# A change to a kernel

A Trainium2 kernel in Tile. Each change is traced through the code before it is run; then its result is given, and at the end why.

## The inputs

From the reference program:

~~~python
D_MODEL = 1024
BATCH = 1
SEQ = 256
DEPTH = 2
GRID_W = 64
CTX_LEN = 256
D_MIX = D_MODEL
NA_HEADS = 8
NA_HEAD_DIM = 64
NA_WIDTH = NA_HEADS * NA_HEAD_DIM
NA_KR = 8
NA_KC = 16
DN_HEAD_DIM = 128
DN_WIDTH = D_MIX - NA_WIDTH
DN_HEADS = DN_WIDTH // DN_HEAD_DIM
DN_CONV = 5
DN_CHUNK = 64
ROPE_THETA = 10000.0
D_FF_DENSE = 2816
N_EXPERTS = 8
TOP_K = 2
D_FF_EXPERT = 3584
N_DENSE = (DEPTH + 1) // 2
N_MOE = DEPTH // 2
DEEPNORM_ALPHA = (2.0 * DEPTH) ** 0.25
DEEPNORM_BETA = (8.0 * DEPTH) ** -0.25
P_IN = 3 * NA_WIDTH + 4 * DN_WIDTH + 4 * DN_HEADS
LN_EPS = 1e-5
RMS_EPS = 1e-6
kernel_name = 'hybrid_natten_gdn_moe_diffusion_block'
_drawn_inputs = setup_inputs
def setup_inputs(seed: int = 0) -> dict:
    key = jax.random.key(seed)
    ks = jax.random.split(key, 32)
    f32 = jnp.float32
    D = D_MODEL
    def nrm(k, shape, s):
        return jax.random.normal(k, shape, f32) * s
    dt = jnp.exp(jax.random.uniform(ks[9], (DEPTH, 2, DN_HEADS), f32, math.log(1e-3), math.log(1e-1)))
    return {
        'x': nrm(ks[0], (BATCH, SEQ, D), 1.0),
        'c': nrm(ks[1], (BATCH, D), 1.0),
        'ctx': nrm(ks[2], (BATCH, CTX_LEN, D), 1.0),
        'c_ctx': nrm(ks[3], (D,), 1.0),
        'w_mod': nrm(ks[4], (DEPTH, D, 6 * D), 0.5 * D ** -0.5),
        'b_mod': nrm(ks[5], (DEPTH, 6 * D), 0.02),
        'w_in': nrm(ks[6], (DEPTH, D, P_IN), D ** -0.5),
        'dn_conv_w': nrm(ks[7], (DEPTH, DN_CONV, 3 * DN_WIDTH), DN_CONV ** -0.5),
        'dn_a_log': jnp.log(jax.random.uniform(ks[8], (DEPTH, 2, DN_HEADS), f32, 1.0, 16.0)),
        'dn_dt_bias': dt + jnp.log(-jnp.expm1(-dt)),
        'dn_norm_g': 1.0 + nrm(ks[10], (DEPTH, DN_HEAD_DIM), 0.02),
        'na_rpb': nrm(ks[11], (DEPTH, NA_HEADS, 2 * NA_KR - 1, 2 * NA_KC - 1), 0.1),
        'na_out_g': 1.0 + nrm(ks[12], (DEPTH, NA_WIDTH), 0.02),
        'w_out': nrm(ks[13], (DEPTH, D_MIX, D), DEEPNORM_BETA * D_MIX ** -0.5),
        'ln1_g': 1.0 + nrm(ks[14], (DEPTH, D), 0.02),
        'ln1_b': nrm(ks[15], (DEPTH, D), 0.02),
        'ln2_g': 1.0 + nrm(ks[16], (DEPTH, D), 0.02),
        'ln2_b': nrm(ks[17], (DEPTH, D), 0.02),
        'ffn_w_gate': nrm(ks[18], (N_DENSE, D, D_FF_DENSE), D ** -0.5),
        'ffn_w_up': nrm(ks[19], (N_DENSE, D, D_FF_DENSE), D ** -0.5),
        'ffn_w_down': nrm(ks[20], (N_DENSE, D_FF_DENSE, D), DEEPNORM_BETA * D_FF_DENSE ** -0.5),
        'moe_router': nrm(ks[21], (N_MOE, D, N_EXPERTS), D ** -0.5),
        'moe_w_gate': nrm(ks[22], (N_MOE, N_EXPERTS, D, D_FF_EXPERT), D ** -0.5),
        'moe_w_up': nrm(ks[23], (N_MOE, N_EXPERTS, D, D_FF_EXPERT), D ** -0.5),
        'moe_w_down': nrm(ks[24], (N_MOE, N_EXPERTS, D_FF_EXPERT, D), DEEPNORM_BETA * D_FF_EXPERT ** -0.5),
    }
def setup_inputs(seed=0):
    import zlib
    import numpy as np
    out = dict(_drawn_inputs(seed))
    spreads = {}
    factors = {'b_mod': 3.564, 'dn_a_log': 4.161, 'dn_norm_g': 44.786, 'na_rpb': 8.0, 'na_out_g': 26.511}
    for name, (base, spread) in spreads.items():
        noise = np.random.default_rng([zlib.crc32(name.encode()), seed]).standard_normal(out[name].shape)
        drawn = base * np.exp(spread * noise) if base else spread * noise
        out[name] = __import__('jax').numpy.asarray(drawn.astype(out[name].dtype))
    for name, factor in factors.items():
        out[name] = (out[name] * factor).astype(out[name].dtype)
    return out
~~~

## The kernel

This version passes the check below. Parts that the changes do not touch are left out, as marked.

~~~python
import math
from contextlib import ExitStack
import numpy as np
import concourse.bass as bass
import concourse.tile as tile
from concourse import bacc, mybir
F32 = mybir.dt.float32
F32R = mybir.dt.float32r
I32 = mybir.dt.int32
AF = mybir.ActivationFunctionType
ALU = mybir.AluOpType
AX = mybir.AxisListType
PSUM = bass.MemoryType.PSUM
DRAM = bass.MemoryType.DRAM
P = 128
D = 1024
KD = D // P
FF = 2816
NFF = FF // P
FE = 3584
NE = 8
ALPHA = 4.0 ** 0.25
LN_EPS = 1e-5
RMS_EPS = 1e-6
NEG = -1e30
def run(*gens):
    gens = list(gens)
    while gens:
        gens = [g for g in gens if next(g, gens) is None]
TURNS = ((0, 0, 7), (3, 0, 7), (1, 0, 4), (4, 0, 7), (1, 4, 7), (5, 0, 7), (2, 0, 4), (6, 0, 7), (2, 4, 7), (7, 0, 7))
ALL = tuple(getattr(mybir.EngineType, n) for n in ("PE", "DVE", "Activation", "Pool", "SP"))
# ... lines 32 to 44 stand in the diff
        ]
    def pool(self, stack, name, bufs=1, side=None, space=None):
        kw = dict(name=name, bufs=bufs, reuse_waits="tile")
        if side:
            kw["side"] = side
        if space is not None:
            kw = dict(name=name, bufs=bufs, space=space)
        return stack.enter_context(self.tc.tile_pool(**kw))
    def mm(self, *a, **k):
        self.nc.tensor.matmul(*a, **k)
    def mm3(self, ps, ah, al, bh, bl, start, stop):
        self.mm(ps, ah, bl, start=start, stop=False)
        self.mm(ps, ah, bh, start=False, stop=False)
        self.mm(ps, al, bh, start=False, stop=stop)
    def split(self, hi, lo, src, eng=None, both=False):
        eng.tensor_copy(hi, src) if both else self.nc.scalar.copy(hi, src)
        (eng or self.nc.vector).tensor_tensor(lo, src, hi.bitcast(F32), ALU.subtract)
    def load(self, src):
        if self.early:
            return self.early.pop(0)
        self.nload += 1
        t = self.slots[self.nload % len(self.slots)] if self.slots else self.raw.tile([P, 2048], F32, name="raw", tag="raw")
        self.nc.sync.dma_start(t[:, 0 : src.shape[-1]], src)
        return t
    def wsplit(self, r, w=2048, eng=(None, None), both=False):
        for j in range((w + 1023) // 1024):
            n = min(1024, w - 1024 * j)
            self.nws += 1
            t = self.wslots[self.nws % 4] if self.wslots else self.wsp.tile([P, 2, 1024], F32R, name="ws", tag="ws")
            self.split(t[:, 0, 0:n], t[:, 1, 0:n], r[:, j * 1024 : j * 1024 + n], eng[j], both)
            yield t[:, 0], t[:, 1]
    def big(self, shape=(P, 512), dt=F32, name="big"):
        return self.pb.tile(list(shape), dt, name=name, tag="b")
    def s2(self, shape, dt=F32, name="s2"):
        return self.pt.tile(list(shape), dt, name=name, tag="t")
    def inp(self, shape, name):
        return self.big(shape, name=name)
    def tmp(self, name):
        return self.pd.tile([P, 4, P], F32, name=name, tag="d")
# ... lines 84 to 89 stand in the diff
        kw = dict(bufs=dict(m=1, g=3).get(tag, 2))
        return self.ps.tile(list(shape), F32, name=name, tag=tag, **kw)
    def run(self):
        nc, tc, I = self.nc, self.tc, self.I
        with ExitStack() as top:
            self.const = c = self.pool(top, "const")
            self.dram = top.enter_context(tc.tile_pool(name="scr", bufs=1, space=DRAM))
            self.cst = c.tile([P, 5, P], F32, name="cst")
            self.st = self.pool(top, "st", bufs=4)
# ... lines 99 to 102 left out
            early = self.pool(pre, "early")
# ... lines 104 to 119 left out
            self.mhalf = c.tile([P, 16], F32, name="mhalf")
# ... lines 121 to 128 left out
            self.x1_d = self.dram.tile([4, P, D], F32, name="x1d")
            self.x2_d = self.dram.tile([4, P, D], F32, name="x2d")
            self.mod_queue = [(0, n) for n in range(4, 12)] + [(1, n) for n in range(12)]
            with pre:
# ... lines 133 to 138 left out
                X = self.xtiles()
                xt = [[self.big(name="xt") for _ in range(2)] for i in range(4)]
                nc.gpsimd.dma_start(self.rope, I["rope"])
                steps = [self.xpose_mod(*self.mod_cols(0, 0, w), w, xt[2 * w : 2 * w + 2], X) for w in range(2)]
# ... lines 143 to 160 left out
        for half in range(2):
# ... lines 162 to 182 left out
        sm = self.s2([P, 4, 2], name="msum")
# ... lines 184 to 223 left out
    def mixer(self, l, X, tail, keep=None):
        nc, tc, I = self.nc, self.tc, self.I
        last = l == 1
        NT = 2 if last else 4
        with ExitStack() as mx:
# ... lines 229 to 379 left out
            NP = [four(4, f"NP{d}") for d in range(2)]
# ... lines 381 to 450 left out
            def stream():
                kas = (s for p in (8, 9) for s in fill_pair(p))
                qas = (s for p in (6, 7) for s in fill_pair(p))
                vas = [fill_tok(0, ch, 4) for ch in range(2)]
                if last:
                    yield from one(kas)
                    yield from one(kas)
                    yield from zipped(heads(2), [one(kas), one(kas)] + vas)
                    yield from zipped(heads(0), [one(qas) for _ in range(4)])
                    done["q"] = True
                    yield from attention()
                    yield from z()
                else:
                    yield from one(kas)
                    yield from one(kas)
                    yield from zipped(heads(2), [one(kas), one(kas), fill_tok(1, 0, NT), fill_tok(1, 1, NT)])
                    yield from zipped(heads(0), vas)
                    done["q"] = True
                    yield from qas
                    yield from attention()
# ... lines 471 to 568 left out
                x1 = self.pool(keep, "x1", side="right").tile([P, 2, D], F32, name="x1")
# ... lines 570 to 574 left out
            S, V = {}, {}
# ... lines 576 to 629 left out
        V[d, i] = [None, S0]
# ... lines 631 to 650 left out
        V[d, i][0] = vn
# ... lines 652 to 751 left out
                st = self.st.tile([P, 4], F32, name="st", tag="st")
# ... lines 753 to 826 left out
        yield from self.merged(4, [flat(t) for t in o], gain, ms)
    def row(self, l, c, w, alloc):
        ts = []
        for hf in range(2):
            ps = self.pst("tp", name="rowps")
            for j in range(4):
                col = self.mods[l][:, c + 4 * hf + j, w : w + 1].broadcast_to([P, P])
                self.mm(ps[:, j * P : (j + 1) * P], col, self.ident, start=True, stop=True)
            t = alloc(hf)
            self.nc.scalar.copy(t, ps)
            ts.append(t)
        return ts
    def merge_out(self, l, w, ms, xs, gr, tags=("acc", "g")):
        st = [self.st.tile([P, 2, 6], F32, name="bst", tag="bst") for i in range(2)]
        tok = lambda i, k: [t[:, i * P : (i + 1) * P] for t in ms[k]]
        for hf in range(2):
# ... lines 843 to 859 left out
        st = [self.st.tile([P, 2, 6], F32, name="bst", tag="bst") for i in range(2)]
        tok = lambda i, k: [t[:, i * P : (i + 1) * P] for t in ms[k]]
        ws = [[], []]
# ... lines 863 to 871 left out
        for hf in range(2):
# ... lines 873 to 880 left out
    def residual(self, x, y, g, alpha, st=None):
# ... lines 882 to 887 left out
    def rows(self, src, tl, alloc=None):
# ... lines 889 to 896 left out
        mv = self.st.tile([P, 2], F32, name="mv", tag="mv")
# ... lines 898 to 903 left out
        mv = self.row_stats(st)
# ... lines 905 to 909 left out
        gb = []
# ... lines 911 to 919 left out
        ts = xs[0:2]
# ... lines 921 to 926 left out
        gb = self.ln_rows(l, which)
# ... lines 928 to 934 left out
    def ffn(self, X, tail):
        nc, I = self.nc, self.I
        m = self.mods[0]
        for half in range(2):
            H = []
            for f in range(11):
# ... lines 941 to 944 left out
                    H.append([tile(f"H{b}") for b in "hl"])
# ... lines 946 to 953 left out
                if half == 0 and f == 0:
                    hls = list(hls)
# ... lines 956 to 965 left out
                sg = self.s2([P, 512], name="sg")
# ... lines 967 to 975 left out
            for w in (None,) if half == 0 else (1, 0):
                tl = range(4) if w is None else (2 * w, 2 * w + 1)
                if w is not None:
                    st = [self.st.tile([P, 2, 6], F32, name="bst", tag="bst") for i in range(2)]
                    steps = self.norm_mod(0, 1, w, [xs[i] for i in tl] + [st], 1, 0, X2, self.x2_d if w == 0 else None)
# ... lines 981 to 997 left out
                if w == 1:
                    self.mod_next(12)
                    run(steps)
        return X2, steps
    def moe(self, x1, ab):
        nc, tc, I = self.nc, self.tc, self.I
        v = nc.vector
        with ExitStack() as st:
            F = self.pool(st, "e")
            F2 = self.pool(st, "e2", bufs=2)
            raw2 = [self.pool(st, f"raw{j}") for j in range(3, NS)]
# ... lines 1009 to 1015 stand in the diff
            nc.sync.dma_start(iota, I["iota"])
            r = [p.tile([P, 2048], F32, name="raw", tag="raw") for p in [self.raw] * 3 + raw2]
            self.slots = [r[3], r[-1], r[-2], r[1], r[2], r[0], *r[-3:3:-1]]
            self.wslots = [p.tile([P, 2, 1024], F32R, name="ws", tag="ws") for p in [self.wsp] * 2 + [wsp2] * 2]
            self.nload, self.nws = 0, 0
            early = self.load_ahead(0)
            gb = [[F2.tile([P, 512], F32, name="gb", tag=t) for hf in range(2)] for t in ("hh", "hl")]
            for j, hf in np.ndindex(2, 2):
                nc.sync.dma_start(gb[j][hf], I["ln"][j, 1:2, 512 * hf : 512 * hf + 512].broadcast_to([P, 512]))
            hT = F.tile([P, KD, 256], F32, name="hT", tag="x")
# ... lines 1026 to 1032 stand in the diff
            lg = F.tile([P, 2, NE], F32, name="lg")
            for i in range(2):
                with tc.high_priority(offset=0 if i else tc.cur_priority - self.mark):
                    tok = slice(i * P, (i + 1) * P)
                    for hf in range(2):
                        pt = self.pst("tp", (P, 4, P), name="xps")
                        for c in range(4):
                            nc.tensor.transpose(pt[:, c], x1[:, i, 512 * hf + c * P : 512 * hf + (c + 1) * P], self.ident)
                        for c in range(4):
# ... lines 1042 to 1062 left out
            V = F.tile([P, 8, NE], F32, name="V")
            pos, sel, gate = (V[:, 2 * j : 2 * j + 2] for j in (1, 2, 3))
            sm = F.tile([P, 2, 4], F32, name="sm")
            v.tensor_tensor(t3, lj, le, ALU.is_equal)
            v.tensor_tensor(t3, t3, before.unsqueeze(1).broadcast_to([P, 2, NE, NE]), ALU.mult)
            v.tensor_tensor(t4, lj, le, ALU.is_gt)
            v.tensor_add(t3, t3, t4)
            v.tensor_reduce(gate, t3, AX.X, ALU.add)
            v.tensor_scalar(sel, gate, 1.5, None, ALU.is_lt)
            pp = self.pst("e", (P, 3, NE), name="pp")
            self.mm(pp[:, 2], self.ones, sel[:, 0], start=True, stop=False)
            self.mm(pp[:, 2], self.ones, sel[:, 1], start=False, stop=True)
# ... lines 1075 to 1089 stand in the diff
            def places(e, oh, part=0):
                for i in range(2):
                    pe, se = pos[part][:, i, e : e + 1], sel[:, i, e : e + 1]
                    v.tensor_scalar(oh[:, i], iota[:, 0:P], pe, se, ALU.is_equal, ALU.mult)
            def pick(e, part=0, oh=None):
                if oh is None:
                    oh = F2.tile([P, 2, P], F32, name="oh", tag="oh", bufs=1)
                    places(e, oh, part)
                for q in range(4):
                    gp = self.pst("e", (P, 2, P), name="gp")
                    for c in range(2):
                        k = 2 * q + c
                        for i in range(2):
                            self.mm(gp[:, c], ht[:, i, k * P : (k + 1) * P], oh[:, i], start=i == 0, stop=i == 1)
# ... lines 1104 to 1112 stand in the diff
                    ye[j] = yh, yl
                for i in range(2):
# ... lines 1115 to 1129 stand in the diff
            for t in self.wslots:
                nc.gpsimd.tensor_copy(t[:, 0, 0:1], gate[:, 1, 0:1])
            split = [list(self.wsplit(r, eng=[None, nc.gpsimd])) for r in early[0:2]]
            v.tensor_tensor(gate, gate, sel, ALU.mult)
            v.tensor_reduce(sm[:, :, 1:2], gate, AX.X, ALU.add)
            v.reciprocal(sm[:, :, 2:3], sm[:, :, 1:2])
            v.tensor_tensor(gate, gate, sm[:, :, 2:3].broadcast_to([P, 2, NE]), ALU.mult)
            key = F.tile([P, NE], F32, name="key")
            rank = F.tile([P, NE], F32, name="rank")
            turn = F.tile([P, NE, NE], F32, name="turn")
# ... lines 1140 to 1153 left out
            full = [P, 8, NE, NE]
            v.tensor_tensor(t6, V.unsqueeze(2).broadcast_to(full), turn.unsqueeze(1).broadcast_to(full), ALU.mult)
            v.tensor_reduce(ordered, t6, AX.X, ALU.add)
            later = F.tile([P, 2, NE], F32, name="later")
            v.tensor_scalar(later, ordered[:, 2:4], -float(P), None, ALU.add)
            numbers = F.tile([P, 2, NE], I32, name="numbers")
            ways = F.tile([P, 2, NE], F32, name="ways")
            full = [P, NE, NV]
            v.tensor_tensor(above, steps.broadcast_to(full), ordered[:, 0].unsqueeze(2).broadcast_to(full), ALU.is_lt)
            v.tensor_reduce(ways[:, 0], above, AX.X, ALU.add)
# ... lines 1164 to 1248 stand in the diff
            return a[(TURNS[0][0], *at)]
        return a[(bass.ds(self.which[t], 1), *at)].rearrange("o p c -> (o p) c")
    def load_ahead(self, t):
        _, n0, n1 = TURNS[t]
        src = []
        for n in range(n0, n1 + 1):
# ... lines 1255 to 1276 stand in the diff
                if n == (n0 + n1) // 2:
                    spread()
# ... lines 1279 to 1309 stand in the diff
                pe, se = pos[0][:, i, e : e + 1], sel[:, i, e : e + 1]
                if b0:
                    nc.vector.tensor_scalar(og[:, 0, i], iota[:, 0:P], pe, se, ALU.is_equal, ALU.mult)
                for r in range(1, nr):
                    c0 = P * r + 256 * (rem == 64)
                    pr = pos[b0 // P][:, i, e : e + 1]
                    nc.vector.tensor_scalar(og[:, r, i], iota[:, c0 : c0 + P], pr, se, ALU.is_equal, ALU.mult)
            for r in range(0 if b0 else 1, nr):
# ... lines 1318 to 1324 stand in the diff
            first, last = k == 0, k == n - 1
            if rem == 32:
                g, first, last = g + 2 * (k % 2), k < 2, k >= n - 2
            self.mm(out[g * rem : (g + 1) * rem], x, w, start=first, stop=last, tile_position=(0, g * rem))
        def gateup(k0, parts):
            if k0 == 0:
                for w in range(0 if b0 else 2, 3 if rem else 2):
                    acc[w] = self.pst("e", name="ga")
            for w, (r, hl) in enumerate(parts if b0 else ()):
                for q in range(2):
                    k, s = k0 + q, slice(512 * q, 512 * q + 512)
                    x = [t[:, k] for t in xe]
                    self.mm3(acc[w], *x, hl[0][:, s], hl[1][:, s], k == 0, k == KD - 1)
            if rem:
                wait.append((k0, parts))
                if not b0 or k0 % 4:
                    for k0, parts in wait:
                        for q in range(2):
                            for w, (r, hl) in enumerate(parts):
                                side(acc[2], w, k0 + q, KD, xr[:, k0 + q], r[:, 512 * q : 512 * q + 512])
                    wait.clear()
        def act():
            hh = hl = hr = None
            if b0:
                hh = F2.tile([P, 4, P], F32R, name="hh", tag="hh")
                hl = F2.tile([P, 4, P], F32R, name="hl", tag="hl")
                sg = F2.tile([P, 512], F32, name="sg", tag="sg")
                nc.scalar.activation(sg, acc[0], AF.Silu)
                nc.vector.tensor_tensor(sg, sg, acc[1], ALU.mult)
                tp = self.pst("tp", (P, 4, P), name="htp")
# ... lines 1355 to 1357 left out
            if rem:
                sr = F2.tile([P, 512], F32, name="sr", tag="sr")
                up = slice(rem, 2 * rem)
                if rem == 64:
                    nc.scalar.activation(sr[up], acc[2][0:64], AF.Silu)
                    nc.vector.tensor_tensor(sr[up], sr[up], acc[2][up], ALU.mult)
                else:
                    both = F2.tile([64, 512], F32, name="both", tag="sg")
                    nc.scalar.copy(both, acc[2][64:128])
                    nc.vector.tensor_tensor(both, both, acc[2][0:64], ALU.add)
                    nc.scalar.activation(sr[up], both[0:32], AF.Silu)
                    nc.vector.tensor_tensor(sr[up], sr[up], both[up], ALU.mult)
# ... lines 1370 to 1376 stand in the diff
        def down(hid, k, part):
            r, hl = part
            for j in range(2 if b0 else 0):
                c = slice(512 * j, 512 * j + 512)
                h = [t[:, k % 4] for t in hid[0:2]]
                self.mm3(y[j], *h, hl[0][:, c], hl[1][:, c], k == 4 * n0, k == 4 * n1 - 1)
            if rem:
                held.append((k, r))
                if k % 2:
                    for kk, r in held:
# ... lines 1387 to 1393 stand in the diff
    cos, sin = np.zeros((256, 128), np.float32), np.zeros((256, 128), np.float32)
    for f, pos in enumerate((t // 64, t % 64)):
        ang = pos.astype(np.float32)[:, None] * inv
        cf, sf = np.cos(ang).astype(np.float32), np.sin(ang).astype(np.float32)
        cos[:, 64 * f : 64 * f + 32] = cf
        cos[:, 64 * f + 32 : 64 * f + 64] = cf
        sin[:, 64 * f : 64 * f + 32] = -sf
        sin[:, 64 * f + 32 : 64 * f + 64] = sf
    r = np.stack([cos, sin]).reshape(2, 2, P, 128)
    return np.ascontiguousarray(r.transpose(2, 0, 1, 3))
def layout(i):
    ca = np.ascontiguousarray
    a = {}
    j = np.arange(P)
    tri = lambda m: m.astype(np.float32)
# ... lines 1409 to 1439 left out
    gd = np.broadcast_to(i["dn_norm_g"][:, None], (2, 4, P))
    a["gain"] = ca(np.stack([gn, gd], 1).transpose(0, 3, 1, 2))
    a["w_out"] = ca(i["w_out"].reshape(2, 2, 4, P, 2, 512).transpose(0, 4, 1, 3, 2, 5)).reshape(2, 2, 2, P, 2048)
    lnT = np.stack([i["ln1_g"], i["ln1_b"], i["ln2_g"], i["ln2_b"]])
    a["lnT"] = ca(lnT.reshape(4, 2, KD, P).transpose(3, 0, 1, 2))
    a["ln"] = ca(np.stack([i["ln1_g"], i["ln1_b"], i["ln2_g"], i["ln2_b"]]))
    gu = np.stack([i["ffn_w_gate"][0], i["ffn_w_up"][0]]).reshape(2, KD, P, NFF, P)
    a["w_gu"] = ca(gu.transpose(3, 2, 0, 1, 4)).reshape(NFF, P, 2048)
    a["w_dn"] = ca(i["ffn_w_down"][0].reshape(2, 11, P, 2, 512).transpose(0, 3, 2, 1, 4)).reshape(2, 2, P, 11 * 512)
# ... lines 1449 to 1456 stand in the diff
    a["m_gu"] = ca(mg.transpose(0, 5, 1, 2, 4, 3, 6)).reshape(NE, 7, 2, 2, P, 2048)
    a["m_dn"] = ca(i["moe_w_down"][0].reshape(NE, 14, 2, P, D).transpose(0, 1, 3, 2, 4)).reshape(NE, 14, P, 2048)
    a["ad"] = ca(np.broadcast_to(ad[:, None], (2, P, 2, 8)))
    return a
def kernel(**inputs):
    from concourse.bass_utils import run_bass_kernel_spmd
    i = {k: np.asarray(v) for k, v in inputs.items()}
    arrays = layout(i)
    nc = bacc.Bacc("TRN2", target_bir_lowering=False, num_devices=1)
# ... lines 1466 to 1475 left out
~~~

## The check

Each version is built for the chip and then run in the instruction-level simulator with its race detector on. The run must end, and the outputs must be finite and agree with the reference within bounds. A version can fail by a data race, a semaphore race, a deadlock, NaN or inf, wrong values, a read of memory that it has not written, or a refusal by the build. The simulator fills memory that was never written with NaN and refuses most reads of bytes that still belong to an earlier tile. Tile gives a tile its slot at its first write; tiles of one tag take their slots in the order in which the code first writes them, while other ready work may be reordered; a deadlock over slots is found when the kernel is built.

## Change 1, to the kernel above

~~~diff
--- before.py
+++ after.py
@@ -32,13 +32,16 @@
 NS = 13
 STEPS = (32, 64, 128, 160, 192)
 NV = len(STEPS)
+USUAL = (2, 4, 3, 1, 1, 0, 0, 0)
+MANY, FEW = (0, 1, 2), (3, 4, 5, 6, 7)
+LEAD = 10
 ORDER = ((2, 0, 3, 4, 5, 1), (4, 0, 1, 2, 5, 3), (3, 0, 1, 2, 5, 4), (1, 2, 3, 4, 0), (1, 2, 0), *[(0, 2, 1)] * 3)
 WAYS = ((0, 32), (0, 64), (P, 0), (P, 32), (P, 64))
 class Kern:
     def __init__(self, tc, I, out):
         self.tc, self.nc, self.I, self.out = tc, tc.nc, I, out
         self.nload, self.nws, self.ne = 0, 0, 0
-        self.early, self.slots, self.wslots, self.first = [], [], [], None
+        self.early, self.slots, self.wslots, self.first, self.tp = [], [], [], None, None
         self.plan = [
             dict(k=[0, 0, 1, 0], tri=[1, 0, 1, 0], sub=[2, 2, 1, 2, 2, 2, 3, 2], pre=0, per=1.75),
             dict(k=[0, 0, 1, 1], tri=[1, 1, 0, 0], sub=[1, 1, 0, 1, 0, 0, 0, 0], pre=2, per=1.3),
@@ -84,6 +87,8 @@
     def ch(self, name="ch"):
         return self.pc.tile([P, 4, P], F32, name=name, tag="c")
     def pst(self, tag, shape=(P, 512), name="ps"):
+        if tag == "tp" and self.tp is not None:
+            return self.tp[:, 0 : math.prod(shape[1:])].rearrange("p (a b) -> p a b", b=shape[-1]) if len(shape) > 2 else self.tp[:, 0 : shape[1]]
         if tag == "e":
             self.ne += 1
             tag = ("acc", "acc", "m")[self.ne % 3]
@@ -1009,7 +1014,7 @@
             wsp2 = self.pool(st, "wsp2", bufs=2)
             rt = F.tile([P, KD, NE], F32, name="rt")
             nc.sync.dma_start(rt, I["router"])
-            cons = F.tile([P, NE + 4, NE], F32, name="cons")
+            cons = F.tile([P, NE + 6, NE], F32, name="cons")
             nc.sync.dma_start(cons, I["cons"])
             before = cons[:, 0:NE]
             iota = F.tile([P, 640], F32, name="iota")
@@ -1026,7 +1031,7 @@
             xe = F.tile([P, 2, KD, P], F32R, name="xe", tag="x")
             xe = [xe[:, j] for j in range(2)]
             ht = F.tile([P, 2, D], F32, name="ht")
-            gy = F.tile([P, 2, 512], F32, name="gy")
+            gyd = self.dram.tile([P, 2, 512], F32, name="gyd")
             lpT = self.pst("e", (NE, 256), name="lpT")
             lgT = F.tile([NE, 256], F32, name="lgT")
             lp = self.pst("e", (P, 2, NE), name="lp")
@@ -1075,15 +1080,20 @@
             self.mm(pp[:, 0], self.stri[1], sel[:, 0], start=True, stop=True)
             self.mm(pp[:, 1], self.stri[1], sel[:, 1], start=True, stop=False)
             self.mm(pp[:, 1], self.ones, sel[:, 0], start=False, stop=True)
+            v.tensor_copy(V[:, 0], pp[:, 2])
+            v.tensor_copy(pos, pp[:, 0:2])
             cnt = F.tile([P, 1], I32, name="cnt")
             steps = cons[:, NE + 2, 0:NV].unsqueeze(1)
             above = F.tile([P, NE, NV], F32, name="above")
-            v.tensor_tensor(above[:, 0:1], steps, pp[:, 2, 0:1].unsqueeze(2).broadcast_to([P, 1, NV]), ALU.is_lt)
-            v.tensor_reduce(sm[:, 0, 3:4], above[:, 0], AX.X, ALU.add)
+            full = [P, NE, NV]
+            v.tensor_tensor(above, steps.broadcast_to(full), V[:, 0].unsqueeze(2).broadcast_to(full), ALU.is_lt)
+            over = F.tile([P, 2, NV], F32, name="over")
+            v.tensor_reduce(over[:, 1].unsqueeze(2), above[:, 1:NE].rearrange("p e s -> p s e"), AX.X, ALU.add)
+            v.tensor_copy(over[:, 0], above[:, 0])
+            v.tensor_tensor(over, over, cons[:, NE + 4 : NE + 6, 0:NV], ALU.is_gt)
+            v.tensor_reduce(sm[:, 0, 3:4], over.rearrange("p w s -> p (w s)"), AX.X, ALU.max)
             v.tensor_copy(cnt, sm[:, 0, 3:4])
-            v.tensor_copy(pos, pp[:, 0:2])
-            v.tensor_copy(V[:, 0], pp[:, 2])
-            way = nc.values_load(cnt[0:1, 0:1], min_val=0, max_val=NV)
+            unusual = nc.values_load(cnt[0:1, 0:1], min_val=0, max_val=1)
             self.which = [0] * len(TURNS)
             base = np.cumsum([0] + [6 * (n1 - n0) for _, n0, n1 in TURNS]).tolist()
             pos = [pos, None]
@@ -1104,9 +1114,12 @@
                     self.split(*(t[:, 2 * q : 2 * q + 2] for t in xe), gp)
             Y = [self.pst("g", name=f"y{j}") for j in range(3)]
             ogT = F.tile([P, 3, 256], F32R, name="ogT")
-            def put_back(e):
-                ye = {}
+            ogF = F.tile([P, 2, 256], F32R, name="ogF")
+            def put_back(e, Y=Y, ogT=ogT, js=(2, 0, 1)):
+                ye, o0 = {}, int(0 not in js)
                 for j, tl, th in ((2, "sr", "og"), (0, "sg", "sr"), (1, "sg", "yh")):
+                    if j not in js:
+                        continue
                     yl = F2.tile([P, 512], F32R, name="yl", tag=tl)
                     yh = F2.tile([P, 512], F32R, name="yh", tag=th, bufs=2 if th == "sr" else 1)
                     self.split(yh, yl, Y[j])
@@ -1115,15 +1128,16 @@
                     tok = slice(i * P, i * P + P)
                     for hf in range(2):
                         sp = self.pst("tp", name="sp")
-                        for n, (o, y) in enumerate((o, y) for o, j in ((1 + hf, 2), (0, hf)) for y in ye[j]):
-                            self.mm(sp, ogT[:, o, tok], y, start=n == 0, stop=n == 3)
+                        parts = [(o, y) for o, j in ((1 + hf, 2), (0, hf)) if j in js for y in ye[j]]
+                        for n, (o, y) in enumerate(parts):
+                            self.mm(sp, ogT[:, o - o0, tok], y, start=n == 0, stop=n == len(parts) - 1)
                         ya = x1[:, i, 512 * hf : 512 * hf + 512]
                         v.scalar_tensor_tensor(ya, sp, gate[:, i, e : e + 1], ya, ALU.mult, ALU.add)
             pick(0)
-            for y in Y:
-                x = xe[1][:, 4:8].bitcast(F32)
-                v.tensor_scalar(y.rearrange("p (a b) -> p a b", a=4), x, 0.0, None, ALU.mult)
-            self.row(1, 40, 0, lambda hf: gy[:, hf])
+            gy = [F2.tile([P, 512], F32, name="gy", tag="sg") for hf in range(2)]
+            self.row(1, 40, 0, lambda hf: gy[hf])
+            for hf in range(2):
+                nc.gpsimd.dma_start(gyd[:, hf], gy[hf])
             v.tensor_reduce(sm[:, :, 0:1], lg, AX.X, ALU.max)
             v.tensor_tensor(gate, lg, sm[:, :, 0:1].broadcast_to([P, 2, NE]), ALU.subtract)
             nc.scalar.activation(gate, gate, AF.Exp)
@@ -1164,85 +1178,167 @@
             v.tensor_tensor(ways[:, 1], ways[:, 0], cons[:, NE + 3], ALU.not_equal)
             v.tensor_copy(numbers[:, 1], ordered[:, 1])
             pos, sel, gate = [ordered[:, 2:4], later], ordered[:, 4:6], ordered[:, 6:8]
+            x1d = self.dram.tile([P, 2 * D], F32, name="x1a")
+            ohs = [F.tile([P, 2, P], F32, name=f"oh{j}") for j in range(2)]
             for i, hf in np.ndindex(2, 2):
                 x = x1[:, i, 512 * hf : 512 * hf + 512]
                 nc.gpsimd.tensor_tensor(x, x, gb[0][hf], ALU.mult)
                 nc.gpsimd.tensor_tensor(x, x, gb[1][hf], ALU.add)
             nc.gpsimd.tensor_scalar(x1, x1, ALPHA, None, ALU.mult)
-            x1d = self.dram.tile([P, 2 * D], F32, name="x1a")
             nc.gpsimd.dma_start(x1d, x1.rearrange("p i c -> p (i c)"))
             nc.gpsimd.memset(x1, 0.0)
-            ohs = [F.tile([P, 2, P], F32, name=f"oh{j}") for j in range(2)]
-            places(TURNS[1][0], ohs[0])
-            for t, (e, n0, n1) in enumerate(TURNS):
-                if t + 1 < len(TURNS):
-                    e1 = TURNS[t + 1][0]
-                    self.which[t + 1] = nc.values_load(
-                        numbers[0:1, 1, e1 : e1 + 1], engines=[mybir.EngineType.SP], min_val=0, max_val=NE - 1
+            def some(e, rem, pos, xr):
+                oh = F2.tile([P, 2, P], F32, name="oh", tag="oh", bufs=1)
+                for i in range(2):
+                    pe, se = pos[:, i, e : e + 1], sel[:, i, e : e + 1]
+                    v.tensor_scalar(oh[:, i, 0:rem], iota[:, 0:rem], pe, se, ALU.is_equal, ALU.mult)
+                gp = self.pst("e", (P, KD, rem), name="gp")
+                for k in range(KD):
+                    for i in range(2):
+                        self.mm(gp[:, k], ht[:, i, k * P : (k + 1) * P], oh[:, i, 0:rem], start=i == 0, stop=i == 1)
+                nc.scalar.copy(xr, gp)
+            def any_routing():
+                for y in Y:
+                    x = xe[1][:, 4:8].bitcast(F32)
+                    v.tensor_scalar(y.rearrange("p (a b) -> p a b", a=4), x, 0.0, None, ALU.mult)
+                self.nload = len(early)
+                v.tensor_copy(numbers[:, 0], ways[:, 0])
+                way = nc.values_load(numbers[0:1, 0, 0:1], min_val=0, max_val=NV)
+                places(TURNS[1][0], ohs[0])
+                for t, (e, n0, n1) in enumerate(TURNS):
+                    if t + 1 < len(TURNS):
+                        e1 = TURNS[t + 1][0]
+                        self.which[t + 1] = nc.values_load(
+                            numbers[0:1, 1, e1 : e1 + 1], engines=[mybir.EngineType.SP], min_val=0, max_val=NE - 1
+                        )
+                    ear = ([self.slots[(base[t] + i + 1) % NS] for i in range(min(NS, base[t + 1] - base[t]))], [] if t else split)
+                    def ahead(w, t=t):
+                        if w and t + 1 < len(TURNS):
+                            self.load_ahead(t + 1)
+                    def again(w):
+                        if w:
+                            self.nload = base[t]
+                            self.load_ahead(t)
+                        else:
+                            pick(e, 1)
+                    def few(b0, rem, ear=ear, ahead=ahead, back=lambda: None, part=0):
+                        self.nload = base[t] + len(ear[0])
+                        self.expert(t, ear, b0, rem, F2, xe, Y, ogT, ahead, back, sel, pos[part:], iota, some)
+                    def go(w):
+                        if w < NV:
+                            few(*WAYS[w])
+                        else:
+                            few(P, 0, ahead=again)
+                            few(P, 0, (ear[0], []), back=lambda: put_back(e), part=1)
+                    def others(ways):
+                        if len(ways) == 1:
+                            return go(ways[0])
+                        with tc.If(way == ways[0], preferred_fallthrough_block=False) as cmp:
+                            go(ways[0])
+                        with cmp.Else():
+                            others(ways[1:])
+                    with tc.If(way != ORDER[e][0], preferred_fallthrough_block=True, label=f"turn{t}" if t else None) as cmp:
+                        others(ORDER[e][1:])
+                    with cmp.Else():
+                        go(ORDER[e][0])
+                    if t + 1 < len(TURNS):
+                        now = self.st.tile([P, 2], I32, name="now", tag="now")
+                        v.scalar_tensor_tensor(now, ogT[:, 0, 0:2].bitcast(F32), 0.0, ways[:, :, e1], ALU.mult, ALU.add)
+                        way = nc.values_load(now[0:1, 0:1], min_val=0, max_val=NV)
+                        far = nc.values_load(now[0:1, 1:2], min_val=0, max_val=1)
+                        tc.mark_branch_hint_location(f"turn{t + 1}", far, ALL)
+                        pick(e1, oh=ohs[t % 2])
+                        put_back(e)
+                        if t + 2 < len(TURNS):
+                            places(TURNS[t + 2][0], ohs[(t + 1) % 2])
+                put_back(TURNS[-1][0])
+                finish()
+            def usual_routing():
+                self.nload = len(early)
+                yf, self.tp = (self.pst("tp", name=n) for n in ("yf", "tp"))
+                which = [None]
+                for e in range(1, NE):
+                    which.append(
+                        nc.values_load(numbers[0:1, 1, e : e + 1], engines=[mybir.EngineType.SP], min_val=0, max_val=NE - 1)
                     )
-                ear = ([self.slots[(base[t] + i + 1) % NS] for i in range(min(NS, base[t + 1] - base[t]))], [] if t else split)
-                def ahead(w, t=t):
-                    if w and t + 1 < len(TURNS):
-                        self.load_ahead(t + 1)
-                def again(w):
-                    if w:
-                        self.nload = base[t]
-                        self.load_ahead(t)
+                def tokens(e, tag):
+                    b0, rem = WAYS[USUAL[e]]
+                    if e and b0:
+                        pick(e)
+                    xr = F2.tile([P, KD, rem], F32, name="xr", tag="xr" + tag, bufs=1) if rem else None
+                    if rem:
+                        some(e, rem, pos[b0 // P], xr)
+                    return xr
+                def stream(ranks, Y, ogT, tag):
+                    last, xr = None, tokens(ranks[0], tag)
+                    for j, e in enumerate(ranks):
+                        b0, rem = WAYS[USUAL[e]]
+                        self.early, done = [], list(split) if e == 0 else []
+                        parts = self.expert_parts(e, 0, 7, b0, rem, F2, xe, xr, Y, ogT, sel, pos, iota, tag)
+                        gateup, act, down, spread = parts
+                        at = lambda name, *at: self.I[name][(bass.ds(which[e], 1), *at)].rearrange("o p c -> (o p) c") if e else self.I[name][(0, *at)]
+                        hid = None
+                        for n in range(8):
+                            self.early = left if e == 0 else []
+                            nxt = None
+                            if n < 7:
+                                self.gate_up(at, n, gateup, b0 > 0, done)
+                                nxt = act()
+                            elif j + 1 < len(ranks):
+                                xr = tokens(ranks[j + 1], tag)
+                            if n == 0 and last is not None:
+                                put_back(*last)
+                            if n == 3:
+                                spread()
+                            if n:
+                                self.way_down(at, n, down, hid, b0 > 0, done)
+                            hid = nxt
+                            self.early = []
+                            yield 4 * (n < 7) + 2 * (n > 0)
+                        last = e, Y, ogT, ((2,) if rem else ()) + ((0, 1) if b0 else ())
+                    put_back(*last)
+                left = list(early)
+                streams = [stream(MANY, Y, ogT, "m"), stream(FEW, [None, None, yf], ogF, "f")]
+                total = [42 * len(MANY) - LEAD, 42 * len(FEW)]
+                got = [-LEAD, 0]
+                while any(streams):
+                    j = min((j for j in range(2) if streams[j]), key=lambda j: got[j] / total[j])
+                    n = next(streams[j], None)
+                    if n is None:
+                        streams[j] = None
                     else:
-                        pick(e, 1)
-                def few(b0, rem, ear=ear, ahead=ahead, back=lambda: None, part=0):
-                    self.nload = base[t] + len(ear[0])
-                    self.expert(t, ear, b0, rem, F2, xe, Y, ogT, ahead, back, sel, pos[part:], iota, ht)
-                def go(w):
-                    if w < NV:
-                        few(*WAYS[w])
-                    else:
-                        few(P, 0, ahead=again)
-                        few(P, 0, (ear[0], []), back=lambda: put_back(e), part=1)
-                def others(ways):
-                    if len(ways) == 1:
-                        return go(ways[0])
-                    with tc.If(way == ways[0], preferred_fallthrough_block=False) as cmp:
-                        go(ways[0])
-                    with cmp.Else():
-                        others(ways[1:])
-                with tc.If(way != ORDER[e][0], preferred_fallthrough_block=True, label=f"turn{t}" if t else None) as cmp:
-                    others(ORDER[e][1:])
-                with cmp.Else():
-                    go(ORDER[e][0])
-                if t + 1 < len(TURNS):
-                    now = self.st.tile([P, 2], I32, name="now", tag="now")
-                    v.scalar_tensor_tensor(now, ogT[:, 0, 0:2].bitcast(F32), 0.0, ways[:, :, e1], ALU.mult, ALU.add)
-                    way = nc.values_load(now[0:1, 0:1], min_val=0, max_val=NV)
-                    far = nc.values_load(now[0:1, 1:2], min_val=0, max_val=1)
-                    tc.mark_branch_hint_location(f"turn{t + 1}", far, ALL)
-                    pick(e1, oh=ohs[t % 2])
-                    put_back(e)
-                    if t + 2 < len(TURNS):
-                        places(TURNS[t + 2][0], ohs[(t + 1) % 2])
-            gb = self.slots[(self.nload + 1) % NS].rearrange("p (j c) -> p j c", j=4)
-            for j in range(4):
-                row = I["ln"][2 + j // 2, 1:2, 512 * (j % 2) : 512 * (j % 2) + 512]
-                nc.sync.dma_start(gb[:, j], row.broadcast_to([P, 512]))
-            xa = self.slots[(self.nload + 2) % NS].rearrange("p (i c) -> p i c", i=2)
-            nc.sync.dma_start(xa.rearrange("p i c -> p (i c)"), x1d)
-            put_back(TURNS[-1][0])
-            for i in range(2):
-                bst = self.st.tile([P, 2, 6], F32, name="bst", tag="bst")
-                mv = self.st.tile([P, 2], F32, name="mv", tag="mv")
-                ts = [x1[:, i, 512 * hf : 512 * hf + 512] for hf in range(2)]
-                for hf in range(2):
-                    v.tensor_tensor(ts[hf], ts[hf], gy[:, hf], ALU.mult)
-                    v.tensor_add(ts[hf], ts[hf], xa[:, i, 512 * hf : 512 * hf + 512])
-                    v.bn_stats(bst[:, hf], ts[hf])
-                v.bn_aggr(mv, bst)
-                v.tensor_scalar(mv[:, 1:2], mv[:, 1:2], LN_EPS, None, ALU.add)
-                nc.gpsimd.tensor_tensor(mv[:, 1:2], mv[:, 1:2], self.mhalf[:, 0:1], ALU.pow)
-                for hf, t in enumerate(ts):
-                    v.scalar_tensor_tensor(t, t, mv[:, 0:1], gb[:, hf], ALU.subtract, ALU.mult)
-                for hf, t in enumerate(ts):
-                    v.scalar_tensor_tensor(t, t, mv[:, 1:2], gb[:, 2 + hf], ALU.mult, ALU.add)
-                    nc.sync.dma_start(self.out[0, i * P : (i + 1) * P, 512 * hf : 512 * hf + 512], t)
+                        got[j] += n
+                self.tp = None
+                finish()
+            def finish():
+                gb = self.slots[(self.nload + 1) % NS].rearrange("p (j c) -> p j c", j=4)
+                for j in range(4):
+                    row = I["ln"][2 + j // 2, 1:2, 512 * (j % 2) : 512 * (j % 2) + 512]
+                    nc.sync.dma_start(gb[:, j], row.broadcast_to([P, 512]))
+                xa = self.slots[(self.nload + 2) % NS].rearrange("p (i c) -> p i c", i=2)
+                nc.sync.dma_start(xa.rearrange("p i c -> p (i c)"), x1d)
+                gy = self.slots[(self.nload + 3) % NS].rearrange("p (h c) -> p h c", c=512)
+                nc.sync.dma_start(gy[:, 0:2], gyd)
+                for i in range(2):
+                    bst = self.st.tile([P, 2, 6], F32, name="bst", tag="bst")
+                    mv = self.st.tile([P, 2], F32, name="mv", tag="mv")
+                    ts = [x1[:, i, 512 * hf : 512 * hf + 512] for hf in range(2)]
+                    for hf in range(2):
+                        v.tensor_tensor(ts[hf], ts[hf], gy[:, hf], ALU.mult)
+                        v.tensor_add(ts[hf], ts[hf], xa[:, i, 512 * hf : 512 * hf + 512])
+                        v.bn_stats(bst[:, hf], ts[hf])
+                    v.bn_aggr(mv, bst)
+                    v.tensor_scalar(mv[:, 1:2], mv[:, 1:2], LN_EPS, None, ALU.add)
+                    nc.gpsimd.tensor_tensor(mv[:, 1:2], mv[:, 1:2], self.mhalf[:, 0:1], ALU.pow)
+                    for hf, t in enumerate(ts):
+                        v.scalar_tensor_tensor(t, t, mv[:, 0:1], gb[:, hf], ALU.subtract, ALU.mult)
+                    for hf, t in enumerate(ts):
+                        v.scalar_tensor_tensor(t, t, mv[:, 1:2], gb[:, 2 + hf], ALU.mult, ALU.add)
+                        nc.sync.dma_start(self.out[0, i * P : (i + 1) * P, 512 * hf : 512 * hf + 512], t)
+            with tc.If(unusual == 0, preferred_fallthrough_block=True) as cmp:
+                usual_routing()
+            with cmp.Else():
+                any_routing()
     def source(self, name, t, *at):
         a = self.I[name]
         if not t:
@@ -1255,22 +1351,29 @@
             src += [("m_gu", t, n, w, h) for h, w in np.ndindex(2, 2)] if n < n1 else []
             src += [("m_dn", t, 2 * (n - 1) + j) for j in range(2)] if n > n0 else []
         return [self.load(self.source(*a)) for a in src[:NS]]
+    def parts(self, src, split, done):
+        r = self.load(src)
+        hls = iter(done.pop(0)) if done and split else self.wsplit(r) if split else iter([None, None])
+        return ((r[:, 1024 * j : 1024 * j + 1024], hl) for j, hl in enumerate(hls))
+    def gate_up(self, at, n, gateup, split, done):
+        for half in range(2):
+            gu = [self.parts(at("m_gu", n, w, half), split, done) for w in range(2)]
+            for j in range(2):
+                gateup(4 * half + 2 * j, [next(g) for g in gu])
+    def way_down(self, at, n, down, hid, split, done):
+        for j2 in range(2):
+            for j, part in enumerate(self.parts(at("m_dn", 2 * (n - 1) + j2), split, done)):
+                down(hid, 4 * (n - 1) + 2 * j2 + j, part)
     def expert_chunks(self, t, early, gateup, act, down, spread, ahead, back, split=True):
         self.early, done = list(early[0]), list(early[1])
         self.nws = 0
         _, n0, n1 = TURNS[t]
-        def parts(src):
-            r = self.load(src)
-            hls = iter(done.pop(0)) if done and split else self.wsplit(r) if split else iter([None, None])
-            return ((r[:, 1024 * j : 1024 * j + 1024], hl) for j, hl in enumerate(hls))
+        at = lambda name, *at: self.source(name, t, *at)
         hid = None
         for n in range(n0, n1 + 1):
             nxt = None
             if n < n1:
-                for half in range(2):
-                    gu = [parts(self.source("m_gu", t, n, w, half)) for w in range(2)]
-                    for j in range(2):
-                        gateup(4 * half + 2 * j, [next(g) for g in gu])
+                self.gate_up(at, n, gateup, split, done)
                 nxt = act()
                 if n == n0:
                     back()
@@ -1279,31 +1382,26 @@
             else:
                 ahead(0)
             if hid is not None:
-                for j2 in range(2):
-                    for j, part in enumerate(parts(self.source("m_dn", t, 2 * (n - 1) + j2))):
-                        down(hid, 4 * (n - 1) + 2 * j2 + j, part)
+                self.way_down(at, n, down, hid, split, done)
             hid = nxt
         ahead(1)
-    def expert(self, t, early, b0, rem, F2, xe, Y, ogT, ahead, back, sel, pos, iota, ht):
+    def expert(self, t, early, b0, rem, F2, xe, Y, ogT, ahead, back, sel, pos, iota, some):
+        e, n0, n1 = TURNS[t]
+        xr = None
+        if rem:
+            xr = F2.tile([P, KD, rem], F32, name="xr", tag="xrm", bufs=1)
+            if b0:
+                some(e, rem, pos[1], xr)
+            else:
+                self.nc.vector.tensor_add(xr, *(t.bitcast(F32)[:, :, 0:rem] for t in xe))
+        gateup, act, down, spread = self.expert_parts(e, n0, n1, b0, rem, F2, xe, xr, Y, ogT, sel, pos, iota, "m")
+        self.expert_chunks(t, early, gateup, act, down, spread, ahead, back, split=b0 > 0)
+    def expert_parts(self, e, n0, n1, b0, rem, F2, xe, xr, Y, ogT, sel, pos, iota, tag):
         nc = self.nc
-        e, n0, n1 = TURNS[t]
         nr = 3 if rem else 1
-        if rem:
-            xr = F2.tile([P, KD, rem], F32, name="xr", tag="xr", bufs=1)
-            if b0:
-                oh = F2.tile([P, 2, P], F32, name="oh", tag="oh", bufs=1)
-                for i in range(2):
-                    pe, se = pos[1][:, i, e : e + 1], sel[:, i, e : e + 1]
-                    nc.vector.tensor_scalar(oh[:, i, 0:rem], iota[:, 0:rem], pe, se, ALU.is_equal, ALU.mult)
-                gp = self.pst("e", (P, KD, rem), name="gp")
-                for k in range(KD):
-                    for i in range(2):
-                        self.mm(gp[:, k], ht[:, i, k * P : (k + 1) * P], oh[:, i, 0:rem], start=i == 0, stop=i == 1)
-                nc.scalar.copy(xr, gp)
-            else:
-                nc.vector.tensor_add(xr, *(t.bitcast(F32)[:, :, 0:rem] for t in xe))
+        o0 = int(tag == "f")
         def spread():
-            if not rem or not b0:
+            if tag == "m" and (not rem or not b0):
                 nc.gpsimd.memset((ogT[:, 1:3] if b0 else ogT[:, 0]).bitcast(F32), 0.0)
             og = F2.tile([P, 3, 2, P], F32, name="og", tag="og", bufs=1)
             for i in range(2):
@@ -1318,7 +1416,7 @@
                 ot = self.pst("tp", (P, 256), name="ot")
                 for i in range(2):
                     nc.tensor.transpose(ot[:, i * P : (i + 1) * P], og[:, r, i], self.ident)
-                nc.vector.tensor_copy(ogT[:, r], ot)
+                nc.vector.tensor_copy(ogT[:, r - o0], ot)
         acc = {}
         y, yr = Y[0:2], Y[2]
         def side(out, g, k, n, x, w):
@@ -1370,7 +1468,7 @@
                 tr = self.pst("tp", (P, 4, rem), name="htr")
                 for j in range(4):
                     nc.tensor.transpose(tr[:, j], sr[up, j * P : (j + 1) * P], self.ident[up, up])
-                hr = F2.tile([P, 4, rem], F32, name="hr", tag="hr")
+                hr = F2.tile([P, 4, rem], F32, name="hr", tag="hr" + tag)
                 nc.any.tensor_copy(hr, tr)
             return hh, hl, hr
         held, wait = [], []
@@ -1387,7 +1485,7 @@
                         for j in range(2):
                             side(yr, j, kk - 4 * n0, 4 * (n1 - n0), hid[2][:, kk % 4], r[:, 512 * j : 512 * j + 512])
                     held.clear()
-        self.expert_chunks(t, early, gateup, act, down, spread, ahead, back, split=b0 > 0)
+        return gateup, act, down, spread
 def rope_tables():
     t = np.arange(256)
     inv = (10000.0 ** (-np.arange(32, dtype=np.float32) / np.float32(32))).astype(np.float32)
@@ -1449,8 +1547,9 @@
     a["router"] = ca(i["moe_router"][0].reshape(KD, P, NE).transpose(1, 0, 2))
     e = np.arange(NE)
     steps = np.array([*STEPS, 999, 999, 999])
-    extra = np.stack([1000.0 * (e == 0), e, steps, [o[0] for o in ORDER]]).astype(np.float32)
-    a["cons"] = ca(np.broadcast_to(np.concatenate([tri(e[None, :] < e[:, None]), extra]), (P, NE + 4, NE)))
+    usual = [[float(sum(w > s for w in ws)) if s < NV else 0.0 for s in range(NE)] for ws in (USUAL[0:1], USUAL[1:])]
+    extra = np.stack([1000.0 * (e == 0), e, steps, [o[0] for o in ORDER], *usual]).astype(np.float32)
+    a["cons"] = ca(np.broadcast_to(np.concatenate([tri(e[None, :] < e[:, None]), extra]), (P, NE + 6, NE)))
     io = [np.where(j // rem % 2 == h, j % rem, -999) for rem in (32, 64) for h in range(2)]
     a["iota"] = ca(np.broadcast_to(np.concatenate([np.arange(P)] + io).astype(np.float32), (P, 640)))
     mg = np.stack([i["moe_w_gate"][0], i["moe_w_up"][0]], 1).reshape(NE, 2, 2, 4, P, 7, 512)
~~~

### Trace

1. The hunks, in order.
   - Constants: `USUAL`, `MANY`, `FEW`, `LEAD` are added, and `self.tp` starts as None.
   - `pst`: tag "tp" may return a view of `self.tp`.
   - `cons` grows from 12 to 14 rows. `gy` leaves SBUF for DRAM `gyd`.
   - The count test becomes `over`/`unusual`, and `way` is loaded later.
   - `put_back` gains `Y, ogT, js`. `ogF` [P,2,256] is added.
   - The zeroing of `Y` moves into `any_routing`, and `gy` becomes two "sg" tiles.
   - The turn loop becomes `any_routing`. A two-stream `usual_routing` and a shared `finish` are added under one `tc.If`.
   - `expert_parts` is cut out of `expert`, and `parts`, `gate_up`, `way_down` out of `expert_chunks`. Tags become "xrm"/"xrf" and "hrm"/"hrf".
   - `layout` appends two rows to `cons`.

2. The `cons` shapes. `tri` gives 8 rows and `extra` gives 4+2, so 14 = NE+6. Each row has 8 entries, because the comprehension pads with 0.0 from s=5. The read `cons[:, NE + 4 : NE + 6, 0:NV]` is [P,2,5] and matches `over`. `over[:, 1].unsqueeze(2)` is [P,5,1], against an input of [P,5,7] reduced on X. Row 0 of `over` is copied before the compare, so all ten values are written.

3. Does the test guarantee that the static ways suffice? For experts 1 to 7 the row is the number of `USUAL[1:]` entries above s: (4,3,1,1,0,0,0) gives 4,2,2,1,0. If the exceedance counts stay at or below these, the sorted counts fit 192,160,64,64,32,32,32. Expert 0 has way 2, hence (2 > s) = 1,1,0,0,0 and at most 128 tokens. The key term 1000 for expert 0 is consistent with rank 0 being expert 0. Any other routing takes the Else, so neither branch is handed counts it cannot hold.

4. `pst` under `self.tp`. In `yf, self.tp = (... for n in ("yf", "tp"))` the generator is exhausted before assignment, so both calls see None and take the two "tp" slots. Later shapes are 512 columns (`htp`, `sp`), 256 (`ot`) and 4*rem (`htr`), all within one 2 KiB bank and all on P partitions. Everything goes through one tile, so a PE write and a DVE or ACT read of it are ordered by the tile's dependencies. `self.tp = None` precedes the tracing of the Else. No third "tp" tile is requested inside the usual branch.

5. PSUM budget: acc 2 + m 1 + g 3 + tp 2 = 8 banks, unchanged. Can the two streams strand an "e" tile? A step allocates `acc[w]` at k0=0 and consumes it in `act()` before the yield. The side matmuls held in `wait` are flushed at k0=2 and k0=6 when `b0` is set, and at every k0 otherwise. `pick` and `some` empty each `gp` before returning. Three consecutive "e" tiles map to acc, acc, m in some rotation, so three are live at most.

6. Accumulators without the zeroing: is an unwritten `Y` read? Rank 0 is (P,0), with js (0,1), so `Y[2]` is untouched and unread. Rank 1, (P,64), writes all three. For `yf`, rem=64 writes partitions 0–63 and 64–127; rem=32 uses g + 2*(k%2), all four quadrants, with start at k<2. The PSUM page of the Trainium skill makes a first-matmul clear reach only the quadrants written, so starts in different quadrants leave each other's sums alone. k runs 0 to 27, with stop at 27 (or 26 and 27). All 128 rows are written before `split` reads them.

7. `ogT`/`ogF`. For tag "f", o0=1: r=1,2 land in `ogF[:, 0]` and `[:, 1]`, both full. `put_back` with js (2,) computes o0=1 and reads index hf. For rank 1, r=0..2 fill `ogT`. `spread` runs at n=3 and the previous rank's `put_back` at n=0, so the overwrite follows the read in code order. The matmul list has 2 entries for few and 4 when all js are present, and stop is at len-1. For rank 0 there are two, on o=0.

8. The early loads. `load_ahead(0)` yields 4 for n=0, 6 for n=1 and the first 3 for n=2, 13 in all. MANY goes first: got -10, then -6, then 0; the tie at 0 picks j=0 again, so n=2 pops the last 3. Then nload 13→14 maps to slot 1, whose first load was consumed at n=0. FEW sets `self.early = []` each step and MANY restores `left`, so no weight is misattributed. In the last trip (n=7) only `way_down` loads.

9. `wslots`. `split` used entries 1,2,3,0, leaving nws=4; usual continues at 1. Only MANY splits. One gateup call uses two entries and issues its matmuls at once, so a cycle of four has its readers already in the code. In the Else `self.nws = 0` gives the same phase.

   `done = list(split)` copies the outer list and iterates the inner ones without consuming them, so tracing the usual branch leaves the Else's `split` intact.

10. Slot tags. `hh`/`hl` have two slots: `hid` plus `nxt`, MANY only, after `gb`'s readers. "hrm"/"hrf" hold two each per stream. "xrm" and "xrf" have bufs=1, rewritten by `tokens` at n=7 after the last gateup at n=6. "og", "sr", "sg", "yh" and "oh" are taken and finished within a step. Sharing "hr" between streams would have been a risk; the separate tags close it.

11. Moved names. `gyd` is written by two gpsimd DMAs and read in `finish` through a tracked DRAM tile; `x1d` likewise. `gy` as [P,4,512] of a 2048 slot, with 0:2 filled, covers both `gy[:, hf]` reads. `numbers[:, 0]` is written from `ways[:, 0]` before `way` loads it. `pos`, `sel` and `gate` are rebound before either branch, and closures see the new values. `at`'s late-bound `e` is used only within its iteration.

12. Does a first write of `Y` inside the branch break slot assignment? `ogT` was already first written inside a `tc.If` and read outside it, so a tile made outside and first written in a branch is an exercised form. `Y` now begins in both branches, each writing before reading. How the builder keeps such slots across If and Else is not printed.

13. Space. Removed: 4 KiB `gy`. Added: 2 KiB `ogF`, 2 KiB "xrf", 2×1 KiB "hrf", and about 100 bytes in `cons` and `over`. Net growth is about 2 KiB; the full sum cannot be formed from the printed lines. SP loads seven expert registers before the streams; the general path loads nine, one a turn.

14. Engine legality: PSUM is read by ACT and DVE only, gpsimd touches SBUF and DRAM, and `over`'s operands start at partition 0.

15. Weighing. No fault was followed to a failure. The riskiest new access is the single shared `self.tp` bank under interleaved streams; it closes because each use is written and drained in code order on one tracked tile. Remaining doubt lies with space and with slots or registers across the large If. The forecast is that the version passes.

Verdict before the run: it passes the check (chance of passing: 70 in 100).

### Result

The version passed the check. It also gave the right result on a Trainium2 chip.

## Why change 1 passed

A near version deadlocked:

~~~text
DeadlockException: Deadlock detected!
Tile og_11142 (needed by I-11143, InstTensorScalarPtr from kernel.py::1417) is waiting for a slot of tag 'og' (without tag= or offset=, a tile's tag is its name) of pool 'e2' (bufs=1); all of that tag's slots are held by og_11072.
Tile hh_10626 (needed by I-10635, InstTensorCopy from kernel.py::63) is waiting for a slot of tag 'hh' (without tag= or offset=, a tile's tag is its name) of pool 'e2' (bufs=2); all of that tag's slots are held by gb_10248, gb_10249.
[cut]
~~~

From that version to this one:

~~~diff
--- before.py
+++ after.py
@@ -1181,12 +1181,11 @@
             x1d = self.dram.tile([P, 2 * D], F32, name="x1a")
             ohs = [F.tile([P, 2, P], F32, name=f"oh{j}") for j in range(2)]
-            def gains():
-                for i, hf in np.ndindex(2, 2):
-                    x = x1[:, i, 512 * hf : 512 * hf + 512]
-                    nc.gpsimd.tensor_tensor(x, x, gb[0][hf], ALU.mult)
-                    nc.gpsimd.tensor_tensor(x, x, gb[1][hf], ALU.add)
-                nc.gpsimd.tensor_scalar(x1, x1, ALPHA, None, ALU.mult)
-                nc.gpsimd.dma_start(x1d, x1.rearrange("p i c -> p (i c)"))
-                nc.gpsimd.memset(x1, 0.0)
+            for i, hf in np.ndindex(2, 2):
+                x = x1[:, i, 512 * hf : 512 * hf + 512]
+                nc.gpsimd.tensor_tensor(x, x, gb[0][hf], ALU.mult)
+                nc.gpsimd.tensor_tensor(x, x, gb[1][hf], ALU.add)
+            nc.gpsimd.tensor_scalar(x1, x1, ALPHA, None, ALU.mult)
+            nc.gpsimd.dma_start(x1d, x1.rearrange("p i c -> p (i c)"))
+            nc.gpsimd.memset(x1, 0.0)
             def some(e, rem, pos, xr):
                 oh = F2.tile([P, 2, P], F32, name="oh", tag="oh", bufs=1)
@@ -1203,5 +1202,4 @@
                     x = xe[1][:, 4:8].bitcast(F32)
                     v.tensor_scalar(y.rearrange("p (a b) -> p a b", a=4), x, 0.0, None, ALU.mult)
-                gains()
                 self.nload = len(early)
                 v.tensor_copy(numbers[:, 0], ways[:, 0])
@@ -1257,5 +1255,4 @@
                 finish()
             def usual_routing():
-                gains()
                 self.nload = len(early)
                 yf, self.tp = (self.pst("tp", name=n) for n in ("yf", "tp"))
~~~

The easiest place to break is slot tag 'hh' of pool 'e2'. `gb = [[F2.tile([P, 512], F32, name="gb", tag=t) ...` puts two `gb` tiles in each of tags "hh" and "hl". Both tags have two slots, which `act()` needs for its own `hh` and `hl`.

In the passing version the only readers that `gains()` would hold, `nc.gpsimd.tensor_tensor(x, x, gb[0][hf], ALU.mult)` and its partner with `gb[1][hf]`, are traced once, before `tc.If(unusual == 0, ...)`. Both pairs can be freed before either branch asks for a slot.

The near version called `gains()` first in `usual_routing`, and again in `any_routing` after the loop that zeroes `Y`. The second set of readers of `gb` is then traced in the Else, after the whole usual branch. The builder's rule is that a tile's release depends on all its accessors, and a branch is scheduled as a unit. So `hh_10626` waits for `gb_10248` and `gb_10249`, whose release waits on readers behind it. The message names that pair. The 'og' wait of `og_11142` on `og_11072` is likely a consequence, but the cut message does not show its chain.

The earlier kernel was protected by the same order: its loop over `gb` stood before the turn loop. The near version's fault was found while building, so it gave no program.

The trace in hindsight. Step 10 came closest to deciding it: "`hh`/`hl` have two slots: `hid` plus `nxt`, MANY only, after `gb`'s readers." It did not ask where those readers must stand relative to the If, and step 15 chose the shared `self.tp` bank as the riskiest access instead. Step 12 left slots across If and Else open as unprinted, and step 13 left the space total open. The pass settles that this version builds with its slots, space and registers.

To carry over. When work is moved into the branches of a runtime If, check each tile written before the If whose slots a branch reuses: if it still has a reader in either branch, it holds its slot through the whole If. Reading such a tile once before the If frees it.
